# A change to a kernel

A Trainium2 kernel in raw Bass for eight cores. Each change is traced through the code before it is run; then its result is given, and at the end why.

## The inputs

From the reference program:

~~~python
D_MODEL = 1024
BATCH = 1
SEQ = 1024
DEPTH = 2
DEC_BATCH = 8
DEC_SEQ = 4
PAST_LEN = 2048
PAGE_SIZE = 128
D_MIX = D_MODEL
D_A = D_MIX // 2
HEAD_A = 64
N_HEADS_A = D_A // HEAD_A
LORA_W = 64
LORA_A = 64
LORA_G = 128
D_A_PROJ = 3 * D_A + LORA_W + LORA_A + LORA_G
SPLITS_A = (D_A, 2 * D_A, 3 * D_A, 3 * D_A + LORA_W, 3 * D_A + LORA_W + LORA_A)
D_B = D_MIX - D_A
S5_GROUP = 16
N_GROUPS_B = D_B // S5_GROUP
S5_STATE = 64
D_IN_AB = D_A_PROJ + D_B
HEAD_C = 128
HALF_C = HEAD_C // 2
N_HEADS_C = D_MIX // HEAD_C
SCALE_C = HALF_C ** -0.5
Q_BLOCK = 128
D_FF = 4 * D_MODEL
RMS_EPS = 1e-6
GN_EPS = 64e-5
DECAY_SCALE = math.exp(-0.5)
LAMBDA_INIT = 0.8 - 0.6 * math.exp(-0.3 * 1)
NEG_INF = -1e30
F32 = jnp.float32
kernel_name = 'hybrid_rwkv7_s5_diffattn_decoder_step'
~~~

The reference program's inputs, by name, type and shape, before any split over the cores:

~~~text
x_prompt: float32 [1, 1024, 1024]
x_sample: float32 [8, 4, 1024]
state_shift: float32 [8, 1792]
state_wkv: float32 [8, 8, 64, 64]
state_ssm_re: float32 [8, 32, 64]
state_ssm_im: float32 [8, 32, 64]
cache_k: float32 [160, 128, 8, 128]
cache_v: float32 [160, 128, 8, 128]
page_table: int32 [8, 16]
c_prompt: float32 [1, 1024]
c_sample: float32 [8, 1024]
norm_mix: float32 [2, 1024]
norm_mlp: float32 [2, 1024]
norm_f: float32 [1024]
w_ada: float32 [2, 1024, 6144]
b_ada: float32 [2, 6144]
w_out: float32 [2, 1024, 1024]
w_up: float32 [2, 1024, 4096]
w_down: float32 [2, 4096, 1024]
w_in_ab: float32 [1024, 2304]
rwkv_mu: float32 [1792]
rwkv_w0: float32 [512]
rwkv_w_up: float32 [64, 512]
rwkv_a0: float32 [512]
rwkv_a_up: float32 [64, 512]
rwkv_g_up: float32 [128, 512]
rwkv_k_k: float32 [512]
rwkv_k_a: float32 [512]
rwkv_r_k: float32 [8, 64]
rwkv_lnx_w: float32 [512]
rwkv_lnx_b: float32 [512]
s5_lam_re: float32 [32, 64]
s5_lam_im: float32 [32, 64]
s5_log_dt: float32 [32]
s5_b_re: float32 [32, 64, 16]
s5_b_im: float32 [32, 64, 16]
s5_c_re: float32 [32, 16, 64]
s5_c_im: float32 [32, 16, 64]
s5_d: float32 [32, 16]
s5_w_glu: float32 [512, 512]
s5_b_glu: float32 [512]
diff_w_qkv: float32 [1024, 3072]
diff_lq1: float32 [64]
diff_lk1: float32 [64]
diff_lq2: float32 [64]
diff_lk2: float32 [64]
diff_subln: float32 [128]
~~~

## The kernel

This version passes the check below. Parts that the changes do not touch are left out, as marked.

~~~python
import math
from contextlib import ExitStack
import numpy as np
import concourse.bass as bass
from concourse import mybir
F32 = mybir.dt.float32
I32 = mybir.dt.int32
F32R = mybir.dt.float32r
ALU = mybir.AluOpType
ACT = mybir.ActivationFunctionType
AX = mybir.AxisListType
P = 128
D = 1024
KT = D // P
CORES = 8
TP, NB, TS = 1024, 1, 4
# ... lines 17 to 25 left out
N_PAIR = 4
ZT = 14
C64 = 64
# ... lines 29 to 35 left out
EPS, GN_EPS = 1e-6, 64e-5
# ... lines 37 to 42 left out
KK_MIN, KK_SCALE = 1e-24, 2.0 ** 40
# ... lines 44 to 46 left out
for _name, _rows in (("norm_mix", 16), ("norm_mlp", 16), ("norm_f", 8), ("rwkv_mu", 14), ("rwkv_w0", 4),
                     ("rwkv_a0", 4), ("rwkv_k_k", 4), ("rwkv_k_a", 4), ("rwkv_r_k", 4), ("rwkv_lnx_w", 4),
                     ("rwkv_lnx_b", 4), ("s5_b_glu", 4), ("diff_subln", 1)):
    VEC[_name] = (sum(n for _, n in VEC.values()), _rows)
N_VEC = sum(n for _, n in VEC.values())
# ... lines 52 to 56 left out
AT_U = AT_IN + 1 + 2 * N_PAIR + ADA_S5[0] - ADA_FIRST
# ... lines 58 to 67 left out
def ada_batch(j):
    first = ADA_FIRST + j * ADA_PAIR
    return range(first, first + ADA_PAIR if j < N_PAIR - 1 else ADA_S5[0])
def pair_order():
    yield from (("rk", 0), ("v", 0))
    for j in range(N_PAIR):
        if j + 1 < N_PAIR:
# ... lines 75 to 94 left out
    before = [i for i in range(n) if slot_of(i) == slot_of(n)]
# ... lines 96 to 122 left out
    return items
KIND = {step: kind for kind, steps in {
    "start": "step masks gain keep consts cond_sig silu vecs_turned cond_turned condT lam_dots lam_exps xin_turned xin_copied "
             "mod_sums mod_copied mod_turned mod_biased",
    "norm": "squares ssq sq_added std h_ready h_scaled h_hi y_hi y_split",
    "split": "w_hi w_split split_used hid_sq hid_hi",
# ... lines 129 to 137 stand in the diff
             "level_copied level_p2 rhs_ready xy xy_copied zq zt_first zt_ready q_first rw_free o_read "
             "states_turned states_copied",
    "state": "state state_new",
    "s5": "shift_turned shout_ready u_done u_copied s5_turned crow_turned crow_copied ut_turned ut_copied toeplitz by_used etx_turned rotated tm_made us_turned us_saved ut_zero "
          "etx_copied ety_turned ety_copied left h_states y_done gelu_done y_turned y_copied s5_states_turned "
          "sfin_rows d_rows dt_exp angles s5_funcs powers input_powers glu_sig glu_used",
# ... lines 144 to 149 left out
class Ledger:
# ... lines 151 to 157 left out
    def sig(self, engine, *steps, by=1):
        name = f"{engine}_{KIND.get(steps[0][0], steps[0][0])}"
        self.count[name] = self.count.get(name, 0) + by
        for step in steps:
            self.at[step] = (name, self.count[name])
        return self.sem(name), by
    def when(self, *step):
        if self.known is None:
            return self.sem("first_build"), 1
        name, value = self.known[step]
        return self.sem(name), value
    def own(self, engine, step):
        name = f"{engine}_{KIND.get(step[0], step[0])}"
        return self.sem(name), self.count[name]
class Region:
    def __init__(self, buf, size):
        self.buf, self.size, self.at = buf, size, 0
    def take(self, *shape, parts=P):
        n = int(np.prod(shape))
# ... lines 177 to 179 left out
        if len(shape) == 1:
            return ap
        names = " ".join(f"d{i}" for i in range(len(shape)))
        return ap.rearrange(f"p ({names}) -> p {names}", **{f"d{i}": s for i, s in enumerate(shape)})
def mid(ap, n):
    return ap.unsqueeze(1).to_broadcast([ap.shape[0], n, ap.shape[1]])
def rep(ap, n):
    return ap.unsqueeze(len(ap.shape)).to_broadcast(list(ap.shape) + [n])
# ... lines 188 to 191 left out
U64, UI64, U16, NUI64, L16, L32, L64 = range(7)
U4, UI4, U4B, NUI4, L4 = range(5)
U_HALF = L8 + 1
U_UNITS = 2 * U_HALF
N_TILE, N_STAGE, TILE_LAG = TP // P, 13, 7
N_ALL = N_PAIR * N_TILE
# ... lines 198 to 204 stand in the diff
        old = (n - 1, i + TILE_LAG) if 0 < n <= N_ALL and i + TILE_LAG < N_STAGE else None
        new = (n, i) if 0 <= n < N_ALL else None
        prep = (n + 1, i) if n + 1 < N_ALL else None
        g, t = divmod(s - N_STAGE, TILE_LAG)
        post = (g, t) if 0 <= g < N_ALL and t < N_POST else None
        step = s - SAMPLE_FIRST if 0 <= s - SAMPLE_FIRST < SAMPLE_STEPS else None
        yield s, old, new, prep, post, step
def fill_plan():
    plan, period = {}, TILE_LAG * N_TILE
    for j in range(N_PAIR - 1):
        first, last = (period * j if j else -TILE_LAG), period * (j + 1) - TILE_LAG
        steps = [("z", j + 1, *divmod(i, KT)) for i in range(3 * len(CHUNKS) * KT)]
# ... lines 217 to 221 left out
    for i, n in enumerate(ada_batch(N_PAIR - 1)):
        s = period * (N_PAIR - 1) + 3 * i + 1
# ... lines 224 to 226 left out
def fill_banks():
    bank, before, last, u = {}, {}, {6: None, 7: None}, 0
    for s in sorted(PLAN):
        for kind, x, n, k in PLAN[s]:
# ... lines 231 to 233 left out
            b = 6 if kind == "ada" and x in ada_batch(N_PAIR - 1) else 6 + u % 2
# ... lines 235 to 242 left out
def place(g):
    j, k = divmod(g, N_TILE)
    return j, k, slice(k * P, k * P + P)
def sets_before_scan():
    yield from (("z", 0), ("z", 1), ("z", 2), ("lw", 0), ("la", 0), ("z", 3), ("lw", 1), ("la", 1), ("z", 4))
    for j in range(2, N_PAIR):
        yield from (("lw", j), ("la", j))
class Memory:
    def __init__(self, nc, ctx):
        def sb(name, shape, dt=F32):
            return ctx.enter_context(nc.sbuf_tensor(name, shape, dt))
# ... lines 254 to 275 left out
        self.msk4 = sb("msk4", [N16, 5, N16])
# ... lines 277 to 287 left out
        self.xo = sb("x_own", [P, KT, TO])[:, :, :]
# ... lines 289 to 293 left out
        self.eps = sb("eps", [P, 4])
        self.banks = ctx.enter_context(nc.psum_tensor("banks", [P, 8, 512], F32))
# ... lines 296 to 316 left out
        self.BON, self.QO = r.take(4, P), r.take(2, P)
        self.Lc, self.E2, self.Am, self.SQ, self.RK = (r.take(P) for _ in range(5))
        self.rowm = r.take(P)
        self.LWA = self.xbuf.rearrange("p (i j t) -> p i j t", i=2, j=N_PAIR)
# ... lines 321 to 324 left out
        self.SF = r.take(N_PAIR, C64)
        self.fewZ, self.few_row = r.take(N_PAIR, 3, TS), r.take(N16)
        self.few_lc, self.few_e2, self.few_sq, self.few_rk, self.few_rn, self.few_kn, self.few_bon, self.few_qo, self.few_rv = (
            r.take(N16) for _ in range(9))
        self.few_e1 = r.take(N_PAIR, TS + 1)
        self.RN, self.KN, self.SQo, self.RV = (r.take(P) for _ in range(4))
# ... lines 331 to 333 left out
        self.few_kr, self.few_ka, self.few_kb = (r.take(2, N16) for _ in range(3))
        self.few_kah = r.take(2, 2, N16)
        self.few_zt, self.few_qt, self.few_v = r.take(N16), r.take(N16), r.take(N16)
        self.few_pw, self.few_ff = r.take(2, N16, parts=N16), r.take(2, N16, parts=N16)
        self.nc_vector = nc.vector
        xo = self.xo.rearrange("p k t -> p (k t)")
        self.SOUT = xo[0:C64, 0:1024].rearrange("p (i c) -> p i c", i=2)
        self.few_rows = self.msk4[:, 1, TS - 1:N16:TS]
        self.half = xo[:, 1024:1026]
        self.kac = xo[:, 1026:1030]
        r = Region(self.Z[:, 0, :, :].rearrange("p i t -> p (i t)"), 3 * T)
        self.fewM = r.take(4, P, parts=N16)
        self.fewKB = r.take(2, N_PAIR, P, parts=N16)
        self.fewRHS, self.fewXY = r.take(2, 2, C64, parts=N16), r.take(2, 2, C64, parts=N16)
        self.few_s, self.few_s1, self.few_tt = (r.take(N_PAIR, C64) for _ in range(3))
        self.fewG, self.fewG3 = r.take(2, 4, N16, parts=N16), r.take(2, N16, parts=N16)
        r = Region(self.xbuf, KT * T)
        self.U = r.take(N_G, L8, G_CH)
        self.yT = r.take(4, T)
# ... lines 353 to 360 left out
        self.BX, self.BY, self.CX, self.CY = (r.take(N_G, G_CH) for _ in range(4))
# ... lines 362 to 381 left out
        self.ETy, self.G1, self.G2, self.q3 = (r.take(8, P) for _ in range(4))
# ... lines 383 to 411 left out
        self.g_m, self.g_f, self.gn, self.sf = (r.take(KT, TO) for _ in range(4))
# ... lines 413 to 434 left out
        led = Ledger(nc, ctx, known)
# ... lines 436 to 443 left out
def sync_program(nc, block, led, m, a, o):
    sig, when = led.sig, led.when
    @block.sync
    def _(sp):
        stream = weight_stream(a)
        def weights(first, last):
            for n in range(first, last):
# ... lines 451 to 455 left out
                for src, c0, cols in stream[n]:
                    kt = src.shape[0] // P
# ... lines 458 to 475 left out
def gpsimd_program(nc, block, led, m, a, o):
    sig, when = led.sig, led.when
    @block.gpsimd
    def _(pool):
        def do(ins, *steps):
            steps = steps or (("step",),)
            ins.then_inc(*sig("pool", *steps))
            pool.wait_ge(*led.own("pool", steps[0]))
# ... lines 484 to 494 left out
        def block_diagonal(ap, n):
            blocks = ap.shape[1] // n
# ... lines 497 to 502 left out
        for mk, n, kind in ([(m.msk[:, i, :], n, kind) for i, n, kind in
# ... lines 504 to 506 left out
            cols = mk.shape[1]
            block_diagonal(mk, n)
            if kind == "u":
                sel(mk, ALU.is_gt, 0, [[1, cols]], -1)
            elif kind == "ui":
                sel(mk, ALU.is_ge, 0, [[1, cols]], -1)
            else:
                sel(mk, ALU.is_gt, 0, [[-1, cols]], 1)
        do(nc.gpsimd.iota(m.pidx[:, :], [[0, 1]], base=0, channel_multiplier=1, allow_small_or_imprecise_dtypes=True))
        do(nc.gpsimd.memset(m.eps[:, 0:1], EPS))
        do(nc.gpsimd.memset(m.eps[:, 1:2], GN_EPS))
# ... lines 518 to 523 stand in the diff
        for h in range(2):
            dma(m.s5rows[0:32, 0, 64 * h:64 * h + 64], a["s5_lam_re"], ("s5_in",))
            dma(m.s5rows[0:32, 1, 64 * h:64 * h + 64], a["s5_lam_im"], ("s5_in",))
            hs = slice(64 * h, 64 * h + 64)
            for dst, src in ((m.BX, ("s5_b_re", "s5_b_im")[h]), (m.BY, ("s5_b_im", "s5_b_re")[h])):
                dma(dst[hs, :, :], a[src].rearrange("g p n -> p g n"), ("s5_in",))
        dma(m.c["LOGDT"], a["s5_log_dt"].rearrange("(o g) -> o g", o=1).to_broadcast([P, N_G]), ("s5_in",))
# ... lines 531 to 586 left out
def tensor_program(nc, block, led, m):
    sig, when = led.sig, led.when
    banks = m.banks
    @block.tensor
    def _(pe):
        def mm(out, lhsT, rhs, start=True, stop=True):
            return nc.tensor.matmul(out, lhsT, rhs, start=start, stop=stop)
        def tr(out, in_):
            k = in_.shape[0]
# ... lines 596 to 758 left out
        for s, old, new, prep, post, step in slots():
# ... lines 760 to 762 left out
            tensor_rwkv_around(pe, led, m, mm, s % TILE_LAG, prep, post)
# ... lines 764 to 767 left out
        for j in range(N_PAIR):
# ... lines 769 to 929 left out
def tensor_rwkv_stage(pe, led, m, mm, tr, g, stage):
    sig, when = led.sig, led.when
    j, _, cols = place(g)
    banks, p = m.banks, g % 2
    a, b, c = 4, 2 * p, 2 * p + 1
    FF, FT, PW, TM, XY, KR, KA, KB = m.FF, m.FT, m.PW, m.TM, m.XY, m.KR[:, g % 3, :, :], m.KA[:, p, :, :], m.KB[:, p, :, :]
# ... lines 936 to 939 left out
    def cell(bank, ch, i, n=1):
# ... lines 941 to 995 left out
    elif stage in (S_L1, S_M1):
# ... lines 997 to 1006 left out
    elif stage in (S_L2, S_M2):
# ... lines 1008 to 1024 left out
        def each(i, lhs, rhs, start=True, stop=True):
# ... lines 1026 to 1039 left out
    else:
        ch = stage - S_C0
        bank, k = (a, b)[ch], g % N_TILE
# ... lines 1043 to 1053 left out
def tensor_rwkv_around(pe, led, m, mm, i, prep, post):
    sig, when = led.sig, led.when
    around, g, q = m.banks[:, 5, :], prep and prep[0], post and post[0]
    def sums(at, lhs, rhs, step):
        mm(around[:, at * P:at * P + P], lhs, rhs).then_inc(*sig("pe", step))
    if i == 1:
        if post:
            pe.wait_ge(*when("qo_sq", q))
            sums(1, m.bd1[:, :], m.SQo, ("var_sum", q))
        if prep:
# ... lines 1064 to 1067 left out
    elif i == 3:
        if post:
            pe.wait_ge(*when("var_read", q))
        if prep:
            pe.wait_ge(*when("kk_clamped", g))
            sums(2, m.bd1[:, :], m.RK, ("bonus_sum", g))
        if post:
            j, _, cols = place(q)
            sums(3, m.lorw[:, 1, j * P:j * P + P], m.sgd[:, cols], ("gate_sum", q))
    elif i == TILE_LAG - 1 and post:
        pe.wait_ge(*when("rw_free", q))
        sums(0, m.bd1[:, :], m.QO[:, q % 2, :], ("mean_sum", q))
def tensor_few(pe, led, m, mm, tr, step):
    sig, when = led.sig, led.when
    bank = m.banks[:, 7, :]
    rows = m.banks[0:N16, 7, :]
    halves = (slice(0, C64), slice(C64, P))
    A_KK, A_RK, D_T, A_RB = range(4)
    units = [(j, h, hs) for j in range(N_PAIR) for h, hs in enumerate(halves)]
    if step == 1:
# ... lines 1088 to 1090 left out
        mm(bank[:, 0:N16], m.bd1[:, :], m.few_sq)
        mm(bank[:, N16:2 * N16], m.bd1[:, :], m.few_rk)
        for j in range(N_PAIR):
# ... lines 1094 to 1107 left out
    elif step == 9:
        pe.wait_ge(*when("few_masked"))
        for h in range(2):
            mm(rows[:, h * N16:h * N16 + N16], m.fewG[:, h, D_T, :], m.fewG3[:, h, :])
            last = mm(rows[:, 64 + h * C64:64 + h * C64 + C64], m.fewG[:, h, A_KK, :], m.fewM[:, 2, halves[h]])
        last.then_inc(*sig("pe", ("few_d2",)))
    elif step == 11:
        pe.wait_ge(*when("few_d2_copied"))
        for h in range(2):
            last = mm(rows[:, h * N16:h * N16 + N16], m.few_pw[:, h, :], m.few_ff[:, h, :])
        last.then_inc(*sig("pe", ("few_d4",)))
    elif step == 13:
        pe.wait_ge(*when("few_f"))
        for h in range(2):
            last = mm(rows[:, h * P:h * P + P], m.few_ff[:, h, :], m.fewRHS[:, h, :, :])
        last.then_inc(*sig("pe", ("few_xy",)))
    elif step == 15:
        pe.wait_ge(*when("few_xy_copied"))
# ... lines 1126 to 1131 left out
        last.then_inc(*sig("pe", ("few_zq",)))
    elif step == 17:
        pe.wait_ge(*when("few_zq_copied"))
# ... lines 1135 to 1140 left out
        last.then_inc(*sig("pe", ("few_du",)))
    elif step == 19:
        pe.wait_ge(*when("few_du_copied"))
        for j, h, hs in units:
            mm(bank[hs, j * C64:j * C64 + C64], m.few_tt[hs, j, :], m.few_s[hs, j, :])
        mm(bank[:, 256:256 + N16], m.bd1[:, :], m.few_qo).then_inc(*sig("pe", ("few_state",)))
    elif step == 21:
        pe.wait_ge(*when("few_square"))
        mm(bank[:, 0:N16], m.bd1[:, :], m.few_sq)
# ... lines 1150 to 1156 stand in the diff
        last.then_inc(*sig("pe", ("few_out",)))
def tensor_s5(pe, led, m, mm, tr, ada):
    sig, when = led.sig, led.when
    banks = m.banks
    def groups(q):
        return [(gg, 8 * q + gg, (gg % 2) * 256) for gg in range(8)]
# ... lines 1163 to 1168 left out
    def toeplitz(q):
# ... lines 1170 to 1172 left out
        for gg, g, _ in groups(q):
# ... lines 1174 to 1200 left out
    def outputs(q):
# ... lines 1202 to 1204 left out
        for gg, g, _ in groups(q):
# ... lines 1206 to 1251 left out
    sig, when = led.sig, led.when
    banks = m.banks
# ... lines 1254 to 1320 left out
def vector_program(nc, block, led, m):
    sig, when = led.sig, led.when
    banks, v = m.banks, nc.vector
    vec = m.vec
    @block.vector
    def _(ve):
        def do(ins, *steps):
            steps = steps or (("step",),)
            ins.then_inc(*sig("vector", *steps))
            ve.wait_ge(*led.own("vector", steps[0]))
        def tt(out, x, y, op, *steps):
            do(v.tensor_tensor(out, x, y, op), *steps)
        def ts(out, x, s1, o1, s2=None, o2=None, steps=()):
            do(v.tensor_scalar(out, x, s1, None, o1) if o2 is None else v.tensor_scalar(out, x, s1, s2, o1, o2), *steps)
        def stt(out, x, s, y, o1, o2, *steps):
# ... lines 1336 to 1345 left out
        V_ = dict(ve=ve, do=do, tt=tt, ts=ts, stt=stt, cp=cp, red=red)
# ... lines 1347 to 1422 left out
        do(v.memset(m.few_row[:, 0:N16:TS], 0.0))
# ... lines 1424 to 1428 left out
        ts(m.kac, m.vecT[:, r:r + N_PAIR], -1.0, ALU.mult, 1.0, ALU.add, steps=[("vecs_made",)])
        def z_mixed(n, c, bank, *steps):
# ... lines 1431 to 1433 left out
            def add(t, cnt, src, *done):
                stt(Z[:, t:t + cnt], src, mu, Z[:, t:t + cnt], ALU.mult, ALU.add, *done)
# ... lines 1436 to 1456 left out
        for s, old, new, prep, post, step in slots():
            for tile in (old, new):
                if tile:
                    vector_rwkv_stage(led, m, V_, *tile)
            if prep:
                vector_rwkv_prep(led, m, V_, *prep)
            if post:
                vector_rwkv_post(led, m, V_, *post)
            if step is not None:
                vector_few(led, m, V_, step)
            fill(late)
            late = PLAN.get(s, ())
        vector_s5(nc, led, m, V_)
# ... lines 1470 to 1482 left out
        def residual_tile(k, gate):
# ... lines 1484 to 1487 left out
            stt(two, banks[:, s:s + 2, 0:CH], gate[:, 0:1], two, ALU.mult, ALU.add)
            stt(x[:, 2 * CH:TP], banks[:, s + 2, 0:TAIL], gate[:, 0:1], x[:, 2 * CH:TP], ALU.mult, ALU.add)
            return n, x[:, TP:T], banks[:, s + 2, TAIL:TAIL + NS], gate[:, 1:2]
        def residual(n, x, ps, gate, *steps):
            stt(x, ps, gate, x, ALU.mult, ALU.add, ("set_free", n), *steps)
# ... lines 1493 to 1503 left out
        def hidden_square(g, t):
            n, _ = next_set()
# ... lines 1506 to 1537 left out
        for _ in range(8):
            next_set()
        def own_rows(dst, block, n, *steps):
            ts(dst, block(0), m.core[:, 1:2], ALU.mult)
            for c in range(1, n):
                stt(dst, block(c), m.core[:, 1 + c:2 + c], dst, ALU.mult, ALU.add, *(steps if c == n - 1 else []))
# ... lines 1544 to 1547 left out
        own_columns(m.xo, m.xT, ("x_own",))
        cp(m.rstd_own[:, OWN:TO], m.rstd[:, TP:T])
        own_rows(m.rstd_own[:, 0:OWN], lambda c: m.rstd[:, c * OWN:c * OWN + OWN], CORES)
        tt(m.ho, m.xo, mid(m.rstd_own, KT), ALU.mult)
# ... lines 1552 to 1564 left out
        for s in range(H_C + 1):
# ... lines 1566 to 1572 left out
            if s >= 1:
# ... lines 1574 to 1578 left out
                stt(P0, P1, st[:, 8:9], P0, ALU.mult, ALU.add, ("probs", s - 1))
        vector_sample_attention(nc, led, m, V_)
# ... lines 1581 to 1586 left out
        stt(m.oo, m.oo, m.st[:, 0, 0:1], m.ro, ALU.mult, ALU.mult, ("o_normed",))
        n_own = [4]
        def own_residual(gate, step):
            for k in range(4):
# ... lines 1591 to 1596 left out
                tt(m.xo[:, ks, :], m.xo[:, ks, :], m.sqo[:, ks, :], ALU.add, *([("own_x", step)] if k == 3 else []))
        def own_norm(step):
            rstd = m.ro[:, 0, :]
            ve.wait_ge(*when("own_std", step))
            tt(m.ho, m.xo, mid(rstd, KT), ALU.mult)
# ... lines 1602 to 1619 left out
def masked_grams(m, tt, stt, p, full, single, g):
    F = m.FF[:, 2 * p:2 * p + 2, :]
    tt(m.G4[:, p, :, :, :], full, m.msk[:, 0:4, 0:C64].unsqueeze(1).to_broadcast([P, 2, 4, C64]), ALU.mult)
    tt(m.G3[:, p, :, :, :], single.unsqueeze(2).to_broadcast([P, 2, 3, C64]),
       m.msk[:, 4:7, 0:C64].unsqueeze(1).to_broadcast([P, 2, 3, C64]), ALU.mult, ("gram_masked", g))
    stt(F, m.G4[:, p, :, 2, :], -1.0, mid(m.eye, 2), ALU.mult, ALU.add, ("f_first", g))
def vector_rwkv_stage(led, m, V_, g, stage):
    ve, do, tt, ts, stt, cp = (V_[x] for x in ("ve", "do", "tt", "ts", "stt", "cp"))
    when, banks, p = led.when, m.banks, g % 2
    j, k, _ = place(g)
    a, b, c = 4, 2 * p, 2 * p + 1
    KR1, QO = m.KR[:, g % 3, 1, :], m.QO[:, p, :]
    us = slice(2 * p, 2 * p + 2)
    F, PW = m.FF[:, us, :], m.PW
    def cells(bank, first=0):
        return banks[:, bank, first * C64:first * C64 + P].rearrange("p (u t) -> p u t", t=C64)
    if stage == S_TM:
        ve.wait_ge(*when("grams", g))
        masked_grams(m, tt, stt, p, banks[:, b:c + 1, 0:256].rearrange("p h (i t) -> p h i t", t=C64),
# ... lines 1639 to 1652 left out
    elif stage in (S_L1, S_M1):
# ... lines 1654 to 1656 left out
    elif stage in (S_L2, S_M2):
# ... lines 1658 to 1665 left out
    elif stage in (S_C0, S_C1):
        ch = stage - S_C0
        q, bank = 2 * k + ch, (a, b)[ch]
        Q, _, D = (m.QTD[:, 2 * p + ch, i, :] for i in range(3))
        if ch == 0:
            ve.wait_ge(*when("q_copied", g))
        stt(m.S1, m.S, m.E1[:, g % 3, ch, C64:C64 + 1], D, ALU.mult, ALU.add)
        ve.wait_ge(*when("state_new", g, ch))
        if q == 2 * N_TILE - 1:
# ... lines 1675 to 1678 left out
        tt(QO[:, ch * C64:ch * C64 + C64], banks[:, bank, 0:C64], Q, ALU.add, ("o_read", g, ch), *([("rw_free", g)] if ch else []))
def vector_rwkv_prep(led, m, V_, g, r):
    ve, do, tt, ts, stt, cp = (V_[x] for x in ("ve", "do", "tt", "ts", "stt", "cp"))
    when, around, p, M = led.when, m.banks[:, 5, :], g % 2, ALU.mult
# ... lines 1683 to 1691 left out
    elif r == 1:
        ve.wait_ge(*when("prep_am", g))
        tt(KA[:, 0, :], m.Am, Zk, M)
        stt(m.RK, Zr, m.vec("rwkv_r_k", j), KA[:, 0, :], M, M, ("rk_ready", g))
    elif r == 2:
        ve.wait_ge(*when("kk_sum", g))
        ts(m.RN, around[:, 0:P], KK_MIN, ALU.max, steps=[("kk_clamped", g)])
        ve.wait_ge(*when("e_l", g))
        tt(chunks(KR[:, 1, :]), chunks(Zr), E1[:, :, 1:C64 + 1], M)
    elif r == 4:
        ve.wait_ge(*when("kk_norm", g))
        stt(m.KN, Zk, m.vec("rwkv_k_k", j), m.RN, M, M)
        tt(KA[:, 1, :], m.KN, m.LWA[:, 1, j, cols], M)
        tt(chunks(KR[:, 0, :]), chunks(m.KN), E1[:, :, 0:C64], M)
        ve.wait_ge(*when("bonus_sum", g))
        tt(m.BON[:, g % 4, :], around[:, 2 * P:3 * P], Zv, M, ("bon", g))
    elif r == 5:
        tt(KA, KA, mid(m.E2, 2), M)
# ... lines 1710 to 1726 stand in the diff
def vector_few(led, m, V_, step):
    ve, do, tt, ts, stt, cp = (V_[x] for x in ("ve", "do", "tt", "ts", "stt", "cp"))
    when, M, A = led.when, ALU.mult, ALU.add
    bank, rows = m.banks[:, 7, :], m.banks[0:N16, 7, :]
    halves = (slice(0, C64), slice(C64, P))
    def z(i):
        return m.fewZ[:, :, i, :]
    def four(ap):
        return ap.rearrange("p (j t) -> p j t", j=N_PAIR)
    def per_pair(name):
        r = VEC[name][0]
        return rep(m.vecT[:, r:r + N_PAIR], TS)
    LW, LA = m.LWA[:, 0, :, TP:T], m.LWA[:, 1, :, TP:T]
    E1 = m.few_e1
    if step == 0:
        cp(four(m.few_e2), LW)
        do(m.nc_vector.tensor_tensor_scan(m.few_lc, m.few_row, m.few_e2, 0.0, M, A))
        tt(four(m.few_kn), z(1), per_pair("rwkv_k_k"), M)
        tt(m.few_sq, m.few_kn, m.few_kn, M)
        ts(four(m.few_rn), LA, -1.0, A)
        tt(four(m.few_rn), four(m.few_rn), per_pair("rwkv_k_a"), M)
        stt(four(m.few_ka[:, 0, :]), four(m.few_rn), 1.0, z(1), A, M)
        tt(four(m.few_rk), z(0), four(m.few_ka[:, 0, :]), M)
        tt(four(m.few_rk), four(m.few_rk), per_pair("rwkv_r_k"), M)
        cp(four(m.few_v), z(2), ("few_lc",))
    elif step == 2:
        ve.wait_ge(*when("few_sums"))
        ts(m.few_rn, bank[:, 0:N16], KK_MIN, ALU.max, steps=[("few_clamped",)])
# ... lines 1755 to 1760 stand in the diff
        tt(four(m.few_kr[:, 1, :]), z(0), E1[:, :, 1:TS + 1], M)
        tt(four(m.few_ka[:, 1, :]), four(m.few_kn), LA, M)
        tt(m.few_ka, m.few_ka, mid(m.few_e2, 2), M)
        wc = E1[:, :, TS:TS + 1].unsqueeze(1).to_broadcast([P, 2, N_PAIR, TS])
        tt(m.few_kb.rearrange("p i (j t) -> p i j t", j=N_PAIR), m.few_ka.rearrange("p i (j t) -> p i j t", j=N_PAIR), wc, M)
        for h in range(2):
            ts(m.few_kah[:, h, :, :], m.few_ka, m.half[:, h:h + 1], M, steps=[("few_ready",)] if h else ())
    elif step == 6:
# ... lines 1769 to 1771 left out
        rows_of = m.few_rows.unsqueeze(2).to_broadcast([N16, N_PAIR, P])
        for i in range(2):
            tt(m.fewKB[:, i, :, :], mid(m.fewM[:, i, :], N_PAIR), rows_of, M)
    elif step == 8:
        ve.wait_ge(*when("few_grams"))
        full = rows[:, 0:160].rearrange("p (h x) -> p h x", h=2)
        tt(m.fewG, full[:, :, 0:64].rearrange("p h (i t) -> p h i t", i=4),
           m.msk4[:, 0:4, :].unsqueeze(1).to_broadcast([N16, 2, 4, N16]), M)
        tt(m.fewG3, full[:, :, 64:80], mid(m.msk4[:, 4, :], 2), M)
        stt(m.few_ff, m.fewG[:, :, 2, :], -1.0, mid(m.ident[0:N16, 0:N16], 2), M, A, ("few_masked",))
    elif step == 10:
        ve.wait_ge(*when("few_d2"))
        cp(m.few_pw, rows[:, 0:2 * N16].rearrange("p (h t) -> p h t", h=2))
        cp(m.fewRHS[:, :, 1, :], rows[:, 64:64 + P].rearrange("p (h v) -> p h v", h=2), ("few_d2_copied",))
    elif step == 12:
        ve.wait_ge(*when("few_d4"))
        tt(m.few_ff, m.few_ff, rows[:, 0:2 * N16].rearrange("p (h t) -> p h t", h=2), A, ("few_f",))
    elif step == 14:
        ve.wait_ge(*when("few_xy"))
        ts(m.fewXY, rows[:, 0:256].rearrange("p (h i v) -> p i h v", h=2, i=2), -1.0, M, steps=[("few_xy_copied",)])
    elif step == 16:
        ve.wait_ge(*when("few_zq"))
        for h, hs in enumerate(halves):
            tt(m.few_zt[hs, :], m.few_kr[hs, 1, :], bank[hs, h * N16:h * N16 + N16], A)
            cp(m.few_qt[hs, :], bank[hs, 32 + h * N16:32 + h * N16 + N16])
        cp(m.few_tt, bank[:, 64:64 + N_PAIR * C64].rearrange("p (j v) -> p j v", j=N_PAIR), ("few_zq_copied",))
    elif step == 18:
        tt(m.few_s1, m.few_s, E1[:, :, TS:TS + 1].to_broadcast([P, N_PAIR, C64]), M)
        ve.wait_ge(*when("few_du"))
        tt(m.few_s1, m.few_s1, bank[:, 0:N_PAIR * C64].rearrange("p (j v) -> p j v", j=N_PAIR), A)
        tt(m.few_qo, bank[:, 256:256 + N16], m.few_qt, A, ("few_du_copied",))
    elif step == 20:
        ve.wait_ge(*when("few_state"))
# ... lines 1805 to 1818 stand in the diff
    when = led.when
    ve, do, tt, ts, stt, cp = (V_[x] for x in ("ve", "do", "tt", "ts", "stt", "cp"))
    banks, v = m.banks, nc.vector
    A, S, M = ALU.add, ALU.subtract, ALU.mult
    LI, DT, AR, AI, MAG8, FR, FI, C1, S1, A4R, A4I, P8C, P8S, LR, DC, TH, W1, W2, W3, W4 = (
        m.c[name] for name in S5_ROWS[1:])
# ... lines 1825 to 1836 left out
    ts(W2, TH, 1.0 / (2 * math.pi), M, ROUND, A)
    ts(W2, W2, ROUND, S)
    stt(TH, W2, -TWO_PI_HI, TH, M, A)
    stt(TH, W2, -TWO_PI_LO, TH, M, A)
    ts(W3, TH, PI_IN, ALU.min, -PI_IN, ALU.max)
    ts(W4, W3, math.pi / 2, A)
    ts(W2, W4, math.pi, ALU.is_gt, -2 * math.pi, M)
    tt(W4, W4, W2, A)
# ... lines 1845 to 1850 left out
    tt(W2, W2, W3, A)
    do(v.reciprocal(W2, W2))
    ts(W3, AR, -1.0, A)
    tt(FR, W3, LR, M)
    tt(W4, AI, LI, M)
    tt(FR, FR, W4, A)
# ... lines 1857 to 1869 left out
    tt(m.BY, m.BY, t2, A)
    cp(m.BX, t1)
    tmp8 = m.q3.rearrange("p g c -> p (g c)")[:, 0:N_G * 8].rearrange("p (g i) -> p g i", g=N_G)
    def double(R, I, first, n, count):
# ... lines 1874 to 1880 left out
        tt(I[:, :, dst], I[:, :, dst], t, A)
# ... lines 1882 to 1891 left out
    for _ in range(3):
# ... lines 1893 to 1896 left out
        tt(P8S, W4, W4, A)
# ... lines 1898 to 1915 left out
    def over(ap, n):
        return ap.unsqueeze(2).to_broadcast([P, 8, n, G_CH])
    def input_powers(q):
# ... lines 1919 to 1927 left out
        tt(m.ABy[:, :, lo, :], m.ABy[:, :, lo, :], t, A)
        cp(m.ABx[:, :, 7, :], m.BX[:, gs, :])
        cp(m.ABy[:, :, 7, :], m.BY[:, gs, :], ("input_powers", q))
    def rotations(q):
# ... lines 1932 to 1940 left out
        tt(s, s, t, A)
# ... lines 1942 to 1959 left out
    for q in range(4):
# ... lines 1961 to 1964 left out
        for gg in range(8):
            g = 8 * q + gg
            stt(m.Tm[:, gg, :], m.ident[:, :], DC[:, g:g + 1], banks[:, 4 + gg // 4, (gg % 4) * P:(gg % 4) * P + P], M, A,
# ... lines 1968 to 1978 left out
        tt(m.G1, m.G1, m.q3, A)
# ... lines 1980 to 1983 left out
        tt(t, t, bx[:, :, P + NB:UW], A, ("rotated", q))
        tt(u, m.h0[:, 1, :, gs].rearrange("p b g -> p g b"), rep(A4I[:, gs], NB), M)
        tt(m.h4[:, :, gs].rearrange("p b g -> p g b"), t, u, S)
        for gg in range(8):
            g = 8 * q + gg
            mag = MAG8[:, g:g + 1].to_broadcast([P, NC8])
            for G in (m.G1, m.G2):
                do(v.tensor_tensor_scan(G[:, gg, :], mag, G[:, gg, :], 0.0, M, A))
# ... lines 1992 to 1997 left out
def vector_sample_attention(nc, led, m, V_):
    when = led.when
    ve, do, tt, ts, stt, cp, red = (V_[x] for x in ("ve", "do", "tt", "ts", "stt", "cp", "red"))
    banks, v, ident = m.banks, nc.vector, m.ident
# ... lines 2002 to 2066 left out
def scalar_program(nc, block, led, m, a):
    sig, when = led.sig, led.when
    banks, vec = m.banks, m.vec
    @block.scalar
    def _(ac):
        def do(ins, *steps):
            steps = steps or (("step",),)
            ins.then_inc(*sig("scalar", *steps))
            ac.wait_ge(*led.own("scalar", steps[0]))
        def act(out, x, f, *steps, bias=0.0, scale=1.0, accum=None):
            kw = {"accum_out": accum} if accum is not None else {}
            do(nc.scalar.activation(out, x, f, bias=bias, scale=scale, **kw), *steps)
# ... lines 2079 to 2087 left out
        for name, (r, n) in VEC.items():
            src = a[name]
            if len(src.shape) == 2:
# ... lines 2091 to 2099 left out
        load(m.pt[:, :], a["page_table"].to_broadcast([P, N_PAGES]), ("params_in",))
        load(m.core[:, :], a["core"].rearrange("(o c) -> o c", o=1).to_broadcast([P, 1 + CORES]), ("params_in",))
# ... lines 2102 to 2109 left out
        act(m.lam[0:1, 2:4], m.lam[0:1, 0:2], ACT.Exp, ("lam_exps",))
        def bias_rows(n, bank):
            layer, s = n // 24, (n % 24) * 2
            for h in range(2):
                act(m.modT[:, layer, s + h, :], banks[:, bank, 256 + h * 16:256 + h * 16 + ND], ACT.Identity,
                    *([("mod_biased", n)] if h else []), bias=m.bT[:, layer * 48 + s + h:layer * 48 + s + h + 1])
# ... lines 2116 to 2125 left out
        def roots(dst, step, **kw):
            n, s = next_set()
            act(m.eps[:, 3:4], m.eps[:, 0:1], ACT.Ln)
            ac.wait_ge(*when("set_done", n))
            for c, (t0, t1) in enumerate(CHUNKS):
                act(dst[:, t0:t1], banks[:, s + c, 0:t1 - t0], ACT.Ln, *([("set_free", n)] if c == 2 else []), **kw)
            act(dst, dst, ACT.Exp, step, scale=-0.5)
        def squares(layer, w, between=None):
# ... lines 2134 to 2140 left out
            if (layer, w) != (0, 0):
                roots(m.rstd, ("std", (layer, w)), bias=m.eps[:, 0:1])
        squares(0, 0)
        modulation(0, ADA_FIRST)
        roots(m.rstd, ("std", (0, 0)), bias=m.eps[:, 0:1])
        ac.wait_ge(*when("gain", 0, 0))
        for k in range(KT):
            ac.wait_ge(*when("h_scaled", 0, 0, k))
            h, G, sh = m.hT[:, k, :], m.gain[:, 0, 0, k, :], m.modT[:, 0, SH_M + k, :]
            for i, cols in enumerate((slice(0, TP), slice(TP, T))):
                act(h[:, cols], h[:, cols], ACT.Identity,
                    *([("h_ready", 0, 0, k)] + ([("h_ready", 0, 0)] if k == KT - 1 else []) if i else []),
                    bias=sh[:, i:i + 1], scale=G[:, i:i + 1])
        def z_scaled(n, c, bank):
            Z, zi, (t0, t1) = m.zbuf(n), z_block(n), CHUNKS[c]
            if c == 0 and n >= 8:
                ac.wait_ge(*when("prep_done", (n - 8) // 3 * N_TILE + N_TILE - 1))
# ... lines 2158 to 2161 left out
            act(Z[:, t0:t1], banks[:, bank, 0:t1 - t0], ACT.Copy, ("z_scaled", n, c), scale=m.keep[:, zi:zi + 1])
# ... lines 2163 to 2184 left out
        def ada(batch):
            for n in list(batch) + [batch[-1] + 1]:
# ... lines 2187 to 2190 left out
        def decay_row(j, i):
# ... lines 2192 to 2195 left out
            for c, (t0, t1) in enumerate(CHUNKS):
                act(m.LWA[:, i, j, t0:t1], banks[:, s + c, 0:t1 - t0], ACT.Sigmoid,
                    *([("set_free", n), *([("lw_ready", j)] if i else [])] if c == 2 else []),
                    bias=vec(("rwkv_w0", "rwkv_a0")[i], j))
# ... lines 2200 to 2211 left out
        ac.wait_ge(*when("vecs_made"))
        late = ()
        for s, old, new, prep, post, step in slots():
            for tile in (old, new):
                if tile:
                    scalar_rwkv_stage(ac, led, m, act, cp, *tile)
# ... lines 2218 to 2224 stand in the diff
            late = PLAN.get(s, ())
        ac.wait_ge(*when("states_turned"))
        cp(m.SOUT[:, 0, :], banks[0:C64, 7, :], ("states_copied",))
        ac.wait_ge(*when("shift_turned"))
        ac.wait_ge(*when("rwkv_done"))
        for i, (bank, cnt) in enumerate(((0, 512), (1, 512), (2, 512), (3, 256))):
            cp(m.shout[:, i * 512:i * 512 + cnt], banks[0:ND, bank, 0:cnt], *([("shout_ready",)] if i == 3 else []))
        c = m.c
        def crow(k):
# ... lines 2234 to 2242 left out
            act(dst[64:128], src[64:128], ACT.Copy, ("crow_copied", k), scale=sign)
        for i in range(U_UNITS):
# ... lines 2245 to 2253 left out
            if i == 5:
                ac.wait_ge(*when("s5_in"))
                act(c["DT"], c["LOGDT"], ACT.Exp, ("dt_exp",))
            if i == 9:
                ac.wait_ge(*when("angles"))
                act(c["MAG8"], c["W1"], ACT.Exp, scale=float(L8))
                act(c["W1"], c["W1"], ACT.Exp)
# ... lines 2261 to 2331 left out
        for ft in range(4):
# ... lines 2333 to 2336 left out
            for c, (t0, t1) in enumerate(CHUNKS):
                act(m.sT[:, t0:t1], banks[:, s + c, 0:t1 - t0], ACT.Sigmoid, *([("glu_sig", ft), ("set_free", n)] if c == 2 else []),
                    bias=vec("s5_b_glu", ft))
# ... lines 2340 to 2342 left out
        def split_norm(layer, w):
            for k in range(KT):
                ac.wait_ge(*when("h_scaled", layer, w, k))
                u, G, sh = m.sq[:, k % 2, :], m.gain[:, layer, w, k, :], m.modT[:, layer, (SH_M, SH_F)[w] + k, :]
                for i, cols in enumerate((slice(0, TP), slice(TP, T))):
                    act(u[:, cols], u[:, cols], ACT.Identity, bias=sh[:, i:i + 1], scale=G[:, i:i + 1])
                cp(m.hhi[:, k, :], u, ("h_hi", layer, w, k))
        ac.wait_ge(*when("s5_out"))
        for _ in range(8):
# ... lines 2352 to 2366 left out
        def down(g):
            for _ in range(KT):
# ... lines 2369 to 2397 left out
        for i in range(4):
            ac.wait_ge(*when("own_done", i))
            act(m.qo[:, 2 * i:2 * i + 2, :], banks[:, i % 4, 0:2 * TO].rearrange("p (h t) -> p h t", h=2), ACT.Copy,
                ("own_free", i), *([("q_own",)] if i == 3 else []), scale=0.125)
# ... lines 2402 to 2405 left out
        for s in range(H_C + 2):
            for c in range(2):
# ... lines 2408 to 2413 left out
                if s < H_C:
# ... lines 2415 to 2417 left out
                    act(m.Pp[:, s % 3, c, :], row, ACT.Exp, ("scores_free", s, c), bias=st[:, 2 + c:3 + c],
# ... lines 2419 to 2427 left out
        act(ro, banks[:, 4:7, 0:KT * TO // 3], ACT.Ln, scale=float(D // P), bias=m.eps[:, 0:1])
        act(ro, ro, ACT.Exp, ("o_std",), scale=-0.5)
        def own_std(step):
            ac.wait_ge(*when("own_x", step))
            act(m.sqo, m.xo, ACT.Square, ("own_squares", step))
            ac.wait_ge(*when("own_summed", step))
            act(m.ro[:, 0, :], banks[:, 4, 0:TO], ACT.Ln, bias=m.eps[:, 0:1])
            act(m.ro[:, 0, :], m.ro[:, 0, :], ACT.Exp, ("own_std", step), scale=-0.5)
# ... lines 2436 to 2448 left out
def scalar_rwkv_stage(ac, led, m, act, cp, g, stage):
    when, banks, p = led.when, m.banks, g % 2
# ... lines 2451 to 2469 left out
    elif stage in (S_L1, S_M1):
# ... lines 2471 to 2473 left out
    elif stage == S_XY:
        ac.wait_ge(*when("xy", g))
        act(m.XY[:, p, :, :, :], banks[:, c, 0:256].rearrange("p (h i v) -> p i h v", h=2, i=2), ACT.Copy, ("xy_copied", g), scale=-1.0)
# ... lines 2477 to 2481 left out
def scalar_rwkv_prep(ac, led, m, act, g, r):
    when = led.when
    j, k, cols = place(g)
    if r == 0:
# ... lines 2486 to 2488 left out
        ac.wait_ge(*(when("z_copied", j, 3 + c) if j else when("z_ready", z_number(0, 1))))
        act(m.SQ, m.Z[:, j % 2, 1, cols], ACT.Square, ("prep_sq", g), scale=m.vec("rwkv_k_k", j))
        act(m.Am, m.LWA[:, 1, j, cols], ACT.Identity, ("prep_am", g), scale=m.vec("rwkv_k_a", j), bias=m.kac[:, j:j + 1])
    elif r == 1:
        ac.wait_ge(*when("prep_lc", g))
        if g >= 3:
# ... lines 2495 to 2517 stand in the diff
    if step == 1:
# ... lines 2519 to 2532 stand in the diff
    for b in range(NB):
        for p in range(N_PAGES):
            e = b * N_PAGES + p
            ac.wait_ge(*when("page_turned", e, 0))
            if e >= 2:
# ... lines 2538 to 2543 left out
        act(m.Ps[:, 0:2048], banks[:, 0:4, :].rearrange("p b k -> p (b k)"), ACT.Exp, bias=ss[:, 3:4],
            accum=ss[:, 4:5])
        act(m.Ps[:, 2048:2048 + NS], m.Sn[:, 0:NS], ACT.Exp, ("s_exp", b), bias=ss[:, 3:4], accum=ss[:, 5:6])
# ... lines 2547 to 2552 left out
def kernel(**inputs):
# ... lines 2554 to 2560 left out
    def build(known):
        nc = bacc.Bacc("TRN2", target_bir_lowering=False, num_devices=CORES)
        a = {k[3:]: nc.dram_tensor(k, v.shape, mybir.dt.from_np(v.dtype), kind="ExternalInput").ap()
# ... lines 2564 to 2566 left out
    _, known = build(None)
    nc, _ = build(known)
    r = run(nc, maps, core_ids=list(range(CORES))).results
# ... lines 2570 to 2575 left out
    return tuple(joined(n) for n, _ in _OUTS)
~~~

## The check

Each version is built for the chip and then run in the instruction-level simulator with its race detector on. The run must end, and the outputs must be finite and agree with the reference within bounds. A version can fail by a data race, a semaphore race, a deadlock, NaN or inf, wrong values, a read of memory that it has not written, or a refusal by the build. The simulator fills memory that was never written with NaN and refuses most reads of bytes that still belong to an earlier tile.

## Change 1, to the kernel above

~~~diff
--- before.py
+++ after.py
@@ -129,9 +129,9 @@
     "tile": "x_tile set_done set_free relu hidden mixed weights_used z_scaled z_ready z_used z_copied",
     "mix_in": "lora_ready sg_ready lw_ready s0_in sout_out rwkv_done vecs_made",
     "prep": "prep_lc prep_sq prep_am e_l rk_ready kk_sum kk_clamped kk_norm bonus_sum bon prep_done",
-    "post": "mean_sum centered qo_sq var_sum var_read gn_std qn_used gate_sum mix_tile",
+    "post": "mean_sum centered qo_sq var_sum var_read gn_std gate_sum mix_tile",
     "few": "few_sums few_lc few_exp few_clamped few_norm few_ready few_turned few_copied few_grams few_masked few_d2 few_d2_copied "
-           "few_d4 few_f few_xy few_xy_copied few_zq few_zq_copied few_du few_du_copied few_state few_square few_var few_std "
+           "few_d4 few_f few_xy few_xy_copied few_zq few_zq_copied few_du few_du_copied few_state few_square few_var few_var_read few_std "
            "few_gate few_mixed few_out few_out_copied",
     "chunk": "tm_turned tm_ready grams f_first gram_masked d2 d2_copied d2_copied_t d4 d4_copied d4_copied_t d8 d8_added "
              "d8_copied f4p f_level level_p1 level_copied_t q_copied "
@@ -198,7 +198,7 @@
 N_POST = 6
 S_TM, S_D2, S_D4, S_D8, S_F, S_L1, S_L2, S_M1, S_M2, S_XY, S_ZQ, S_C0, S_C1 = range(N_STAGE)
 N16 = N_PAIR * TS
-SAMPLE_FIRST, SAMPLE_STEPS = (N_PAIR - 1) * TILE_LAG * N_TILE + 2, 26
+SAMPLE_FIRST, SAMPLE_STEPS = (N_PAIR - 1) * TILE_LAG * N_TILE + 2, 27
 def slots():
     for s in range(-TILE_LAG, TILE_LAG * (N_ALL - 1) + N_STAGE + N_POST):
         n, i = divmod(s, TILE_LAG)
@@ -518,6 +518,21 @@
         do(nc.gpsimd.memset(m.eps[:, 2:3], LN_SCALE / 2), ("masks",))
         pool.wait_ge(*when("h_ready", 0, 0))
         dma(m.SOUT[:, 1, :].rearrange("p (h k) -> p h k", k=C64), a["state_wkv"][0].rearrange("h v k -> v h k"), ("s0_in",))
+        def inverse_root(ap, *steps):
+            do(nc.gpsimd.tensor_scalar(ap, ap, -0.5, None, ALU.pow), *steps)
+        for _, _, _, prep, post, step in slots():
+            if prep and prep[1] == 2:
+                pool.wait_ge(*when("kk_clamped", prep[0]))
+                inverse_root(m.RN, ("kk_norm", prep[0]))
+            if post and post[1] == 3:
+                pool.wait_ge(*when("var_read", post[0]))
+                inverse_root(m.RV, ("gn_std", post[0]))
+            if step == 2:
+                pool.wait_ge(*when("few_clamped"))
+                inverse_root(m.few_rn, ("few_norm",))
+            if step == 22:
+                pool.wait_ge(*when("few_var_read"))
+                inverse_root(m.few_rv, ("few_std",))
         pool.wait_ge(*when("few_out_copied"))
         dma(o["s_wkv"][0].rearrange("h v k -> v h k"), m.SOUT[:, 1, :].rearrange("p (h k) -> p h k", k=C64), ("sout_out",))
         pool.wait_ge(*when("rwkv_done"))
@@ -1150,7 +1165,7 @@
         for j in range(N_PAIR):
             last = mm(bank[:, N16 + j * TS:N16 + j * TS + TS], m.lorw[:, 1, j * P:j * P + P], m.sgd[:, TP:T])
         last.then_inc(*sig("pe", ("few_var",)))
-    elif step == 24:
+    elif step == 25:
         pe.wait_ge(*when("few_mixed"))
         for j in range(N_PAIR):
             last = tr(bank[0:C64, j * P:j * P + P], m.few_s1[:, j, :])
@@ -1710,17 +1725,19 @@
         tt(KB.rearrange("p i (c t) -> p i c t", c=2), KA.rearrange("p i (c t) -> p i c t", c=2),
            E1[:, :, C64:C64 + 1].unsqueeze(1).to_broadcast([P, 2, 2, C64]), M, ("prep_done", g))
 def vector_rwkv_post(led, m, V_, g, t):
-    ve, tt, stt = (V_[x] for x in ("ve", "tt", "stt"))
+    ve, tt, ts, stt = (V_[x] for x in ("ve", "tt", "ts", "stt"))
     when, around, QO = led.when, m.banks[:, 5, :], m.QO[:, g % 2, :]
     j, _, cols = place(g)
     if t == 1:
         ve.wait_ge(*when("mean_sum", g))
         stt(QO, around[:, 0:P], -1.0 / C64, QO, ALU.mult, ALU.add, ("centered", g))
-    elif t == 4:
+    elif t == 3:
+        ve.wait_ge(*when("var_sum", g))
+        ts(m.RV, around[:, P:2 * P], 1.0 / C64, ALU.mult, GN_EPS, ALU.add, steps=[("var_read", g)])
+    elif t == 5:
         ve.wait_ge(*when("gn_std", g))
-        tt(QO, QO, m.RV, ALU.mult, ("qn_used", g))
+        tt(QO, QO, m.RV, ALU.mult)
         stt(QO, QO, m.vec("rwkv_lnx_w", j), m.BON[:, g % 4, :], ALU.mult, ALU.add)
-    elif t == 5:
         ve.wait_ge(*when("gate_sum", g))
         stt(m.mT[:, j, cols], QO, m.vec("rwkv_lnx_b", j), around[:, 3 * P:4 * P], ALU.add, ALU.mult, ("mix_tile", g),
             *([("rwkv_done",)] if g == N_ALL - 1 else []))
@@ -1755,6 +1772,7 @@
         tt(m.few_bon, bank[:, N16:2 * N16], m.few_v, M)
         cp(m.few_s, bank[:, 64:64 + N_PAIR * C64].rearrange("p (j v) -> p j v", j=N_PAIR))
     elif step == 4:
+        ve.wait_ge(*when("few_exp"))
         ve.wait_ge(*when("few_norm"))
         tt(m.few_kn, m.few_kn, m.few_rn, M)
         tt(four(m.few_kr[:, 0, :]), four(m.few_kn), E1[:, :, 0:TS], M)
@@ -1805,14 +1823,17 @@
         tt(m.few_s1, m.few_s1, bank[:, 0:N_PAIR * C64].rearrange("p (j v) -> p j v", j=N_PAIR), A)
         stt(m.few_qo, bank[:, 256:256 + N16], -1.0 / C64, m.few_qo, M, A)
         tt(m.few_sq, m.few_qo, m.few_qo, M, ("few_square",))
-    elif step == 23:
+    elif step == 22:
+        ve.wait_ge(*when("few_var"))
+        ts(m.few_rv, bank[:, 0:N16], 1.0 / C64, M, GN_EPS, A, steps=[("few_var_read",)])
+    elif step == 24:
         ve.wait_ge(*when("few_std"))
         tt(m.few_qo, m.few_qo, m.few_rv, M)
         tt(four(m.few_qo), four(m.few_qo), per_pair("rwkv_lnx_w"), M)
         tt(four(m.few_qo), four(m.few_qo), per_pair("rwkv_lnx_b"), A)
         tt(m.few_qo, m.few_qo, m.few_bon, A)
         tt(m.mT[:, 0:N_PAIR, TP:T], four(m.few_qo), four(bank[:, N16:2 * N16]), M, ("few_mixed",))
-    elif step == 25:
+    elif step == 26:
         ve.wait_ge(*when("few_out"))
         cp(m.SOUT[:, 1, :], bank[0:C64, :], ("few_out_copied",))
 def vector_s5(nc, led, m, V_):
@@ -2218,7 +2239,7 @@
             if prep:
                 scalar_rwkv_prep(ac, led, m, act, *prep)
             if post:
-                scalar_rwkv_post(ac, led, m, act, *post, prep)
+                scalar_rwkv_post(ac, led, m, act, *post)
             if step is not None:
                 scalar_few(ac, led, m, act, step)
             fill(late)
@@ -2495,23 +2516,13 @@
             ac.wait_ge(*when("rw_free", g - 3))
         act(m.E1[:, g % 3, :, 1:C64 + 1], m.Lc.rearrange("p (c t) -> p c t", c=2), ACT.Exp, scale=-DECAY)
         act(m.E2, m.Lc, ACT.Exp, ("e_l", g), scale=DECAY)
-    elif r == 3:
-        ac.wait_ge(*when("kk_clamped", g))
-        act(m.RN, m.RN, ACT.Ln, scale=KK_SCALE)
-        act(m.RN, m.RN, ACT.Exp, ("kk_norm", g), scale=-0.5, bias=m.eps[:, 2:3])
-def scalar_rwkv_post(ac, led, m, act, g, t, prep):
+def scalar_rwkv_post(ac, led, m, act, g, t):
     when = led.when
     if t == 1:
         ac.wait_ge(*when("centered", g))
+        if g:
+            ac.wait_ge(*when("var_sum", g - 1))
         act(m.SQo, m.QO[:, g % 2, :], ACT.Square, ("qo_sq", g))
-    elif t == 3:
-        if prep:
-            ac.wait_ge(*when("kk_clamped", prep[0]))
-        if g:
-            ac.wait_ge(*when("qn_used", g - 1))
-        ac.wait_ge(*when("var_sum", g))
-        act(m.RV, m.banks[:, 5, P:2 * P], ACT.Ln, ("var_read", g), scale=1.0 / C64, bias=m.eps[:, 1:2])
-        act(m.RV, m.RV, ACT.Exp, ("gn_std", g), scale=-0.5)
 def scalar_few(ac, led, m, act, step):
     when, bank = led.when, m.banks[:, 7, :]
     lc = m.few_lc.rearrange("p (j t) -> p j t", j=N_PAIR)
@@ -2519,14 +2530,6 @@
         ac.wait_ge(*when("few_lc"))
         act(m.few_e1[:, :, 1:TS + 1], lc, ACT.Exp, scale=-DECAY)
         act(m.few_e2, m.few_lc, ACT.Exp, ("few_exp",), scale=DECAY)
-    elif step == 3:
-        ac.wait_ge(*when("few_clamped"))
-        act(m.few_rn, m.few_rn, ACT.Ln, scale=KK_SCALE)
-        act(m.few_rn, m.few_rn, ACT.Exp, ("few_norm",), scale=-0.5, bias=m.eps[:, 2:3])
-    elif step == 22:
-        ac.wait_ge(*when("few_var"))
-        act(m.few_rv, bank[:, 0:N16], ACT.Ln, scale=1.0 / C64, bias=m.eps[:, 1:2])
-        act(m.few_rv, m.few_rv, ACT.Exp, ("few_std",), scale=-0.5)
 def scalar_sample_attention(nc, ac, led, m, act, cp):
     when = led.when
     banks = m.banks
~~~

### Trace

1. Hunks, in order.
- KIND: "post" loses `qn_used`; "few" gains `few_var_read`.
- `SAMPLE_STEPS` goes from 26 to 27.
- gpsimd: a new loop over `slots()` applies an in-place power of -0.5 to `m.RN`, `m.RV`, `m.few_rn` and `m.few_rv`, signalling `kk_norm`, `gn_std`, `few_norm` and `few_std`.
- `tensor_few`: the output transposes move from step 24 to 25.
- `vector_rwkv_post`: t==3 reads bank 5 into `RV`; the old t==4 and t==5 bodies join at t==5.
- `vector_few`: step 4 gains a `few_exp` wait; step 22 reads bank 7 into `few_rv`; 23 becomes 24 and 25 becomes 26.
- scalar: the Ln/Exp pairs go, with their waits; `qo_sq` gains a wait on `var_sum` of g-1.

2. Names. `sig("pool", ("kk_norm", g))` gives `pool_prep`, `gn_std` gives `pool_post`, and `few_norm` and `few_std` share `pool_few`. The counters are per engine, so the vector's `vector_post`, now carrying `var_read`, cannot be met by a pool increment. Pool's `do` waits for its own count after each instruction, so values rise one by one. At most three semaphore names are added against the 256 on the core, of which some are reserved; the total in use is not printed.

3. Is the new operand legal? `RN` and `RV` are `r.take(P)`, SBUF fp32 [128,128]; `few_rn` and `few_rv` are SBUF [128,16]. GpSimd touches no PSUM: the PSUM reads are done by `ts(m.RV, around[:, P:2 * P], ...)` on the vector engine, with one PSUM input. The call has the same argument form as the vector helper's `v.tensor_scalar(out, x, s1, None, o1)`. Whether pow exists on GpSimd the Trainium skill does not say; no printed line forbids it.

4. Values. The old form computed exp(-0.5·ln(x·2^40) + `LN_SCALE`/2), intended as x^-0.5. The new form is x^-0.5 directly, with x at least 1e-24, hence at most 1e12. The variance was ln(x/64 + eps); now `1.0 / C64, ALU.mult, GN_EPS, ALU.add` makes the same sum, positive by 64e-5. The few versions match, `few_clamped` clamping first. Finite, same numbers.

5. Slot arithmetic. Post t = (s-13) mod 7 = (s+1) mod 7, prep index i = s mod 7. So prep 2 and post 3 fall in one slot. For s=16: i=2 with prep g=3, and post g=0, t=3. Vector runs prep before post, so it emits `kk_clamped` 3 and then `var_read` 0. Pool waits in that order. At s=-5 there is only prep g=0; near the end, s=233 has g=31, t=3 and no prep. Pool's order agrees on every trip.

6. Deadlock? Take tile q. Vector `centered` is in slot i=0; scalar `qo_sq` in the same slot waits `var_sum` q-1, issued by PE seven slots earlier; PE `var_sum` is at i=1; vector `var_read` at i=2; PE at i=3 waits `var_read` and `kk_clamped`; vector waits `kk_norm` and then, in post t==5, `gn_std` at i=4. Each wait points to an earlier slot or an earlier position in the slot. Before its loop pool needs only `h_ready` and the masks, and afterwards `few_out_copied`. No cycle appears.

7. Sample steps. They occupy slots 170 to 196; `slots()` ends at 235. Vector step 22 waits `few_var` from PE step 21; pool emits `few_std`; vector step 24 emits `few_mixed`; PE step 25 emits `few_out`; vector step 26 copies. PE's step-25 write to bank 7 follows `few_mixed`, hence the step-22 and step-24 reads. The last ada batch uses bank 6, per `b = 6 if kind == "ada" and x in ada_batch(N_PAIR - 1)`.

8. Removed order, step 4 of few: `few_norm` formerly came from scalar after `few_exp`. Vector reads `E1` and `few_e2` there; `ve.wait_ge(*when("few_exp"))` restores the edge.

9. Bank 5. Could vector's variance read meet a PE write? PE writes `var_sum`, then `kk_sum` at i==1. With a prep, vector has already waited `kk_sum`, later on PE, before the variance read; without one it waits `var_sum` itself. PE's next writes, at i==3, wait `var_read`, and `kk_clamped` if there is a prep. The former scalar read beside vector's clamp is gone, so one pairing of engines disappears. At i==4 vector reads the bonus after `bonus_sum`, with `gate_sum` issued directly behind it on PE; those two matmuls and that read are unchanged, and three vector instructions after `kk_norm` stand before the read. `mean_sum` waits `rw_free`, emitted in slot i=5, after the gate read at i=4.

10. `RV` and `RN` reuse. Vector writes `RV` for g after having waited `gn_std` g-1 and read it at t==5. Pool writes it between `var_read` and `gn_std`. `RN` follows the same pattern between r==2 and r==4. Both are closed on both sides.

11. `SQo` reuse. Scalar once waited `var_sum` g at t==3; PE reads `SQo` there. The replacement `ac.wait_ge(*when("var_sum", g - 1))` precedes the rewrite. `QO` is rewritten by vector at t==5 after `gn_std`, which follows `var_read`, `var_sum`, `qo_sq`: scalar's read is finished.

12. `SQ` and `Am` reuse. Scalar's wait on `kk_clamped` g at r==3 also kept its r==0 writes for g+1 behind PE's `kk_sum` g and vector's `m.Am` read at r==1. Does another edge remain? PE itself waits `kk_clamped` g at i==3, and its matmuls complete in program order. Scalar waiting on a PE result from a later slot inherits the edge. Scalar's S_L1 stage falls in slot i=5 and S_M1 in slot i=0, before the prep call; their waits are left out. `xy` at i=2 covers `SQ` for g≥2, because that PE stage follows the i=1 sums. For g=0, nothing but fills and the S_TM stage at s=0 lies between; scalar lines 2451 to 2469 and the start of r==0 are not printed. PE cannot transpose or form grams of tile 0 before vector's `prep_done` 0, so a scalar wait on that work ahead of the rewrite would close the gap.

13. `E2` and `Lc`: scalar's r==1 writes wait `prep_lc` g, emitted by vector after its r==5 use of `E2` for g-1. `E1` keeps `rw_free` g-3.

14. Weighing. No printed line yields a fault. The riskiest access is scalar's rewrite of `SQ` and `Am`, which lost a direct wait; what closes it is partly unseen. Next comes pow on GpSimd. The forecast is a pass.

Verdict before the run: it passes the check (chance of passing: 71 in 100).

### Result

The version was refused by the build.

~~~text
AssertionError: tensor_scalar on nc.gpsimd: op0=pow and op1=bypass must each be one of bypass, add, subtract, mult, max, min, is_equal, is_gt, is_ge, is_le, is_lt, the Pool engine's TENSOR_SCALAR op set (neuron-cc: NCC_IXCG966 "Instruction engine check failed (Pool)"; a bit-vector op pair is a Vector-engine-only form there, NCC_IBIR766). not_equal and the bit-vector ops run on nc.vector.tensor_scalar; divide, pow, mod and abs_max on neither engine's tensor_scalar
  line 439, in decoder_step: gpsimd_program(nc, block, led, m, a, o)
  line 478, in gpsimd_program: @block.gpsimd
  line 526, in _: inverse_root(m.RN, ("kk_norm", prep[0]))
  line 522, in inverse_root: do(nc.gpsimd.tensor_scalar(ap, ap, -0.5, None, ALU.pow), *steps)
~~~

## Why change 1 failed

Another version passed the same check. Against the failing version:

~~~diff
--- before.py
+++ after.py
@@ -341,6 +341,7 @@
         self.few_rows = self.msk4[:, 1, TS - 1:N16:TS]
         self.half = xo[:, 1024:1026]
         self.kac = xo[:, 1026:1030]
+        self.power = xo[:, 1030:1031]
         r = Region(self.Z[:, 0, :, :].rearrange("p i t -> p (i t)"), 3 * T)
         self.fewM = r.take(4, P, parts=N16)
         self.fewKB = r.take(2, N_PAIR, P, parts=N16)
@@ -515,11 +516,12 @@
         do(nc.gpsimd.iota(m.pidx[:, :], [[0, 1]], base=0, channel_multiplier=1, allow_small_or_imprecise_dtypes=True))
         do(nc.gpsimd.memset(m.eps[:, 0:1], EPS))
         do(nc.gpsimd.memset(m.eps[:, 1:2], GN_EPS))
+        do(nc.gpsimd.memset(m.power, -0.5))
         do(nc.gpsimd.memset(m.eps[:, 2:3], LN_SCALE / 2), ("masks",))
         pool.wait_ge(*when("h_ready", 0, 0))
         dma(m.SOUT[:, 1, :].rearrange("p (h k) -> p h k", k=C64), a["state_wkv"][0].rearrange("h v k -> v h k"), ("s0_in",))
         def inverse_root(ap, *steps):
-            do(nc.gpsimd.tensor_scalar(ap, ap, -0.5, None, ALU.pow), *steps)
+            do(nc.gpsimd.tensor_tensor(ap, ap, m.power.to_broadcast(list(ap.shape)), ALU.pow), *steps)
         for _, _, _, prep, post, step in slots():
             if prep and prep[1] == 2:
                 pool.wait_ge(*when("kk_clamped", prep[0]))
~~~

The new helper `inverse_root` issues `nc.gpsimd.tensor_scalar(ap, ap, -0.5, None, ALU.pow)`. While the program is being assembled, the first call is `inverse_root(m.RN, ("kk_norm", prep[0]))`. There the builder compares op0=pow and op1=bypass with the Pool engine's TENSOR_SCALAR set: bypass, add, subtract, mult, max, min, is_equal, is_gt, is_ge, is_le, is_lt. Bypass is in the set and pow is not, so the assertion ends the build before any ordering or value is examined. The rule comes from the message alone. The message adds that pow runs on neither engine's tensor_scalar, so moving the same call to `nc.vector` would not have helped.

The repair reserves `self.power = xo[:, 1030:1031]`, fills it with `do(nc.gpsimd.memset(m.power, -0.5))`, and calls `nc.gpsimd.tensor_tensor(ap, ap, m.power.to_broadcast(list(ap.shape)), ALU.pow)`. The exponent is now a tensor operand of a different instruction, which the builder accepts with pow. This cures the fault: the refused instruction is gone and the mathematics x^-0.5 is unchanged. The new column stands next to `self.kac = xo[:, 1026:1030]` and does not overlap it.

On a chip. The build refuses this version, so no program exists and nothing reaches a chip.

The trace in hindsight. Step 3 went wrong. It asked "whether pow exists on GpSimd" and closed with "no printed line forbids it". Legality was taken from matching argument form with the vector helper's `v.tensor_scalar(out, x, s1, None, o1)`, which says nothing about the op or the engine.

The printed code gave warning signs, though not the set itself. Every printed `ts` call uses mult, add, subtract, min, max or a comparison, and every printed inverse root in the kernel as it stood used an Ln and Exp pair on the scalar engine. No printed line of that kernel used `ALU.pow` on any engine.

Step 14 ranked pow second, behind the reuse of `SQ` and `Am`, although a refused instruction is met on every schedule and before any race. That reuse, which step 12 left partly unseen, is unchanged in the passing version, and its run reported no race there. The same run supports the slot arithmetic and the waits. One count in step 6 is off: scalar's `qo_sq` for q stands at i=0 and PE's `var_sum` for q-1 at i=1 of the round before, so it is issued six slots earlier, not seven; the wait still points backwards.

To carry over. When a change moves arithmetic to GpSimd with an ALU op that the kernel has not used before, check that op against the set allowed for that exact instruction on that engine. `tensor_scalar` and `tensor_tensor` on Pool do not accept the same ops.
